# A change to a kernel

A Trainium2 kernel in raw Bass. Each change is traced through the code before it is run; then its result is given, and at the end why.

## The inputs

From the reference program:

~~~python
D_MODEL = 1024
BATCH = 1
SEQ = 1024
DEPTH = 1
HEAD_DIM = 64
QBLK = 128
RMS_EPS = 1e-6
NEG = -1e30
FORCE = 1e30
A_HEADS = 4
A_QK = HEAD_DIM // 2
A_V = HEAD_DIM
B_HEADS = 4
B_KV = 2
B_WINDOW = 128
C_HEADS = 8
C_KV = 2
CMP_LEN = 32
CMP_STRIDE = 16
CMP_HID = 128
SLC_LEN = 64
SLC_TOPN = 8
SLC_QBLK = 64
C_WINDOW = 512
A_W = A_HEADS * A_V
B_W = B_HEADS * HEAD_DIM
C_W = C_HEADS * HEAD_DIM
D_MIX = A_W + B_W + C_W
KV_B = B_KV * HEAD_DIM
KV_C = C_KV * HEAD_DIM
N_GATES = 3 * C_HEADS
SPLIT_SIZES = (A_W, A_W, A_W, A_W, B_W, KV_B, KV_B, B_W, C_W, KV_C, KV_C, KV_C, KV_C, KV_C, KV_C, N_GATES, C_W)
IN_COLS = 4 * A_W + 2 * B_W + 2 * KV_B + 2 * C_W + 6 * KV_C + N_GATES
kernel_name = 'hybrid_diffattn_swa_nsa_parallel_heads'
_drawn_inputs = setup_inputs
def setup_inputs(seed: int = 0) -> dict:
    key = jax.random.key(seed)
    ks = jax.random.split(key, 17)
    f32 = jnp.float32
    nrm = lambda k, shape, sc: jax.random.normal(k, shape, dtype=f32) * sc
    return {
        'x': nrm(ks[0], (BATCH, SEQ, D_MODEL), 1.0),
        'norm_w': 1.0 + nrm(ks[1], (DEPTH, D_MODEL), 0.02),
        'w_in': nrm(ks[2], (DEPTH, D_MODEL, IN_COLS), D_MODEL ** -0.5),
        'w_out': nrm(ks[3], (DEPTH, D_MIX, D_MODEL), D_MIX ** -0.5),
        'diff_lq1': nrm(ks[4], (DEPTH, A_QK), 0.1),
        'diff_lk1': nrm(ks[5], (DEPTH, A_QK), 0.1),
        'diff_lq2': nrm(ks[6], (DEPTH, A_QK), 0.1),
        'diff_lk2': nrm(ks[7], (DEPTH, A_QK), 0.1),
        'diff_subln': 1.0 + nrm(ks[8], (DEPTH, A_V), 0.02),
        'sinks': nrm(ks[9], (DEPTH, B_HEADS), 1.0),
        'cmp_pe_k': nrm(ks[10], (DEPTH, CMP_LEN, HEAD_DIM), 0.1),
        'cmp_pe_v': nrm(ks[11], (DEPTH, CMP_LEN, HEAD_DIM), 0.1),
        'cmp_wk1': nrm(ks[12], (DEPTH, CMP_LEN * HEAD_DIM, CMP_HID), (CMP_LEN * HEAD_DIM) ** -0.5),
        'cmp_wk2': nrm(ks[13], (DEPTH, CMP_HID, HEAD_DIM), CMP_HID ** -0.5),
        'cmp_wv1': nrm(ks[14], (DEPTH, CMP_LEN * HEAD_DIM, CMP_HID), (CMP_LEN * HEAD_DIM) ** -0.5),
        'cmp_wv2': nrm(ks[15], (DEPTH, CMP_HID, HEAD_DIM), CMP_HID ** -0.5),
        'final_norm': 1.0 + nrm(ks[16], (D_MODEL,), 0.02),
    }
def setup_inputs(seed=0):
    import zlib
    import numpy as np
    out = dict(_drawn_inputs(seed))
    spreads = {}
    factors = {'norm_w': 4.959,
     'diff_lq1': 4.69,
     'diff_lk1': 5.856,
     'diff_lq2': 8.0,
     'diff_lk2': 8.0,
     'diff_subln': 8.0,
     'sinks': 8.0,
     'cmp_pe_k': 8.0,
     'cmp_pe_v': 4.816,
     'cmp_wk1': 3.094,
     'cmp_wk2': 3.08,
     'final_norm': 2.86}
    for name, (base, spread) in spreads.items():
        noise = np.random.default_rng([zlib.crc32(name.encode()), seed]).standard_normal(out[name].shape)
        drawn = base * np.exp(spread * noise) if base else spread * noise
        out[name] = jnp.asarray(drawn.astype(out[name].dtype))
    for name, factor in factors.items():
        out[name] = (out[name] * factor).astype(out[name].dtype)
    return out
~~~

## The kernel

This version passes the check below. Parts that the changes do not touch are left out, as marked.

~~~python
from contextlib import ExitStack
import numpy as np
import concourse.bass as bass
from concourse import mybir
F32 = mybir.dt.float32
F32R = mybir.dt.float32r
F16 = mybir.dt.float16
BF16 = mybir.dt.bfloat16
I32 = mybir.dt.int32
ALU = mybir.AluOpType
ACT = mybir.ActivationFunctionType
AX = mybir.AxisListType
P = 128
D = 1024
S = 1024
KT = D // P
NT = S // P
HD = 64
A_QK = 32
EPS = 1e-6
NEG = -1e30
BIG = 3e38
TINY = 2.0 ** -126
PSCALE = 2.0 ** 14
A_H, B_H, C_H, KV = 4, 4, 8, 2
RC = C_H // KV
# ... lines 27 to 29 left out
BW = 256
NCMP = 63
SEL_T = 4
NSLC = 16
CPL = 16
# ... lines 35 to 41 stand in the diff
    return 2.0 ** (-2.0 * (h + 1))
def score_layout(n_tiles):
# ... lines 44 to 51 left out
    def __init__(self, eng, sem, start=0):
        self.eng, self.sem, self.start, self.n = eng, sem, start, 0
# ... lines 54 to 57 left out
class Ring:
    def __init__(self, nc, ctx, hi, lo):
        self.raw = ctx.enter_context(nc.sbuf_tensor("w_raw", [P, KT, P], F32))
        self.hi, self.lo = hi, lo
        self.stage = ctx.enter_context(nc.sbuf_tensor("staged", [P, 2, HALF], F32))
class FillSignals:
    def __init__(self, nc, ctx):
        def sem(name):
            return ctx.enter_context(nc.semaphore(name))
        self.loaded, self.high, self.low = sem("fill_loaded"), sem("fill_high"), sem("fill_low")
        self.done, self.tanh, self.copied = sem("fill_done"), sem("fill_tanh"), sem("fill_copied")
        self.stored = [sem(f"fill_stored{i}") for i in range(2)]
        self.loads, self.stores = 1, FIRST_OF["diff"]
        self.splits = self.halves = self.tanhs = 0
class Filler:
    def __init__(self, nc, sig, ring, w_feat, xh, xl, banks, first, last, feat_dram, gate_dram):
        self.nc, self.ring, self.w, self.xh, self.xl, self.banks = nc, ring, w_feat, xh, xl, banks
        self.first, self.last, self.feat, self.gate = first, last, feat_dram, gate_dram
        self.halves = 2 * (last - first)
        self.sig, self.loads, self.splits, self.before, self.tanhs = sig, sig.loads, sig.splits, sig.halves, sig.tanhs
        self.stores = 16 * sig.stores
# ... lines 79 to 85 left out
    def load(self, sp, j):
        if not self.has(j):
            return
        sp.wait_ge(self.sig.low, self.splits + j - 1)
        sp.dma_start(self.ring.raw[:, :, :], self.w[self.first + j]).then_inc(self.sig.loaded, 16)
    def split_high(self, act, j):
        if not self.has(j):
            return
        act.wait_ge(self.sig.loaded, 16 * (self.loads + j - 1))
        if j >= 2:
            act.wait_ge(self.sig.done, self.before + 2 * (j - 1))
        self.nc.scalar.copy(self.ring.hi[:, (self.first + j) % 2, :, :], self.ring.raw[:, :, :]).then_inc(self.sig.high, 1)
    def split_low_on_vector(self, dve, j):
        if not self.has(j):
            return
        s = (self.first + j) % 2
        dve.wait_ge(self.sig.high, self.splits + j)
        self.nc.vector.tensor_tensor(self.ring.lo[:, s, :, :], self.ring.raw[:, :, :],
                                     self.ring.hi[:, s, :, :].bitcast(F32), ALU.subtract).then_inc(self.sig.low, 1)
    def split_low(self, pool, j):
# ... lines 106 to 109 left out
        self.nc.gpsimd.tensor_tensor(self.ring.lo[:, s, :, :], self.ring.raw[:, :, :],
                                     self.ring.hi[:, s, :, :].bitcast(F32), ALU.subtract).then_inc(self.sig.low, 1)
        pool.wait_ge(self.sig.low, self.splits + j)
    def project(self, pe, u, ks):
        j, h = u // 2, u % 2
        s = (self.first + j) % 2
        bank = self.banks[u % len(self.banks)]
        cols = slice(HALF * h, HALF * h + HALF)
        for k in ks:
            if k == 0 and h == 0 and j >= 1:
                pe.wait_ge(self.sig.low, self.splits + j)
            if k == 0 and u >= len(self.banks):
                pe.wait_ge(self.sig.copied, self.before + u + 1 - len(self.banks))
            a, b = self.ring.hi[:, s, k, :], self.ring.lo[:, s, k, :]
            self.nc.tensor.matmul(bank[:, :], a, self.xh[:, k, cols], start=(k == 0), stop=False)
            self.nc.tensor.matmul(bank[:, :], a, self.xl[:, k, cols], start=False, stop=False)
            mm = self.nc.tensor.matmul(bank[:, :], b, self.xh[:, k, cols], start=False, stop=(k == KT - 1))
            if k == KT - 1:
                mm.then_inc(self.sig.done, 1)
    def copy_out(self, act, u, scale=1.0):
        act.wait_ge(self.sig.done, self.before + u + 1)
        act.wait_ge(self.sig.stored[u % 2], self.stores + 16 * (u // 2))
        self.nc.scalar.activation(self.ring.stage[:, u % 2, :], self.banks[u % len(self.banks)][:, :], ACT.Copy,
                                  scale=scale).then_inc(self.sig.copied, 1)
    def gate_tanh(self, act, u):
        act.wait_ge(self.sig.done, self.before + u + 1)
        act.wait_ge(self.sig.stored[u % 2], self.stores + 16 * (u // 2))
        self.nc.scalar.activation(self.ring.stage[:, u % 2, :], self.banks[u % len(self.banks)][:, :], ACT.Tanh,
                                  scale=0.5).then_inc(self.sig.tanh, 1)
# ... lines 139 to 143 left out
    def store(self, sp, u):
        c, h = self.first + u // 2, u % 2
        to = self.feat[c] if c < GATE else self.gate[c - GATE]
        sp.wait_ge(self.sig.copied, self.before + u + 1)
        sp.dma_start(to[:, HALF * h:HALF * h + HALF], self.ring.stage[:, u % 2, :]).then_inc(self.sig.stored[u % 2], 16)
    def wait_stored(self, sp):
        for i in range(2):
            sp.wait_ge(self.sig.stored[i], self.stores)
    def finish(self, sp):
        for i in range(2):
# ... lines 154 to 173 stand in the diff
    V_BOUND, V_LEAST = D / 2.0 ** 30, 1e-19
    with ExitStack() as ctx:
        def sb(name, shape):
            return ctx.enter_context(nc.sbuf_tensor(name, shape, F32))
        def sem(name):
            return ctx.enter_context(nc.semaphore(name))
        wr = sb("slab_raw_x_turned_c_weights", [P, XS * D])
        xt = [yr[:, i, :] for i in range(XS)] + [wr[:, D * i:D * (i + 1)] for i in range(XS)]
        raws = [by_k(flat(ya[:, :, :])[:, 0:KT * WA]), by_k(wr[:, 0:KT * WB])]
        highs = [by_k(ring.hi[:, :, :, :].rearrange("p a k n -> p (a k n)")), by_k(flat(stacks[:, 0:4, :])[:, 0:KT * WB])]
        lows = [by_k(ring.lo[:, :, :, :].rearrange("p a k n -> p (a k n)")), by_k(flat(stacks[:, 4:8, :])[:, 0:KT * WB])]
# ... lines 185 to 210 left out
        left, right = sem("feat_left_copied"), sem("feat_right_copied")
        f_out = sig.stored
# ... lines 213 to 219 stand in the diff
            return t[:, KT // 2 * h:KT // 2 * (h + 1), :]
        def columns(t, i):
# ... lines 222 to 232 left out
        def firsts(q):
            return sum(1 + s for s, _ in TILES[0:q])
# ... lines 235 to 241 left out
        def _(sp):
# ... lines 243 to 253 left out
            def load_chunk(c):
                if c >= 1:
                    sp.wait_ge(f_low, c)
                sp.dma_start(ring.raw[:, :, :], w_feat[c]).then_inc(f_in if c <= LAST else sig.loaded, 16)
            def store(c):
                for h, copied in ((0, left), (1, right)):
                    sp.wait_ge(copied, c + 1)
                    sp.dma_start(feat_dram[c, :, HALF * h:HALF * h + HALF], ring.stage[:, h, :]).then_inc(f_out[h], 16)
# ... lines 262 to 287 left out
            for i in range(4):
                sp.dma_start(lam_in[:, i, :], lams[i:i + 1, :].partition_broadcast(P)).then_inc(consts_in, 16)
            sp.dma_start(qsc[:, :], query_scale).then_inc(consts_in, 16)
# ... lines 291 to 306 stand in the diff
                        for g in range(KV):
                            src = feat_dram[KWKC + g, HD:P, :] if kv == 0 else feat_dram[VC, HD * g:HD * (g + 1), :]
# ... lines 309 to 314 stand in the diff
                act.wait_ge(weighted, i + 1)
                nc.scalar.copy(columns(xh, i), turned(i)).then_inc(x_high, 1)
# ... lines 317 to 320 left out
            def roots(j):
# ... lines 322 to 325 left out
                nc.scalar.activation(pair(rs, j), pair(ss, j), ACT.Sqrt, scale=1.0 / D, bias=epsc[:, 0:1]).then_inc(squares, 1)
            def size(v, s, at, to):
                act.wait_ge(low, 2 * s + 2)
                act.wait_ge(zeroed, 6)
                part = raws[s][:, :, at:to]
                nc.scalar.activation(part, part, ACT.Square, scale=nmax[:, 0:1], accum_out=wsq[:, v:v + 1]).then_inc(w_sized, 1)
            def value_inverses():
                act.wait_ge(w_spread, 1)
                nc.scalar.activation(vscale[:, 1, :], spread, ACT.Sqrt, scale=V_BOUND).then_inc(w_sized, 1)
            def value_scales(j):
                act.wait_ge(v_scaled, 1)
                act.wait_ge(r_set, j + 1)
                for i in (2 * j, 2 * j + 1):
                    nc.scalar.activation(rv[:, i, :], vscale[:, 0, :], ACT.Copy, scale=rs[:, i:i + 1]).then_inc(rv_set, 1)
# ... lines 340 to 347 left out
            def split_chunk(c):
# ... lines 349 to 353 left out
                nc.scalar.copy(ring.hi[:, c % 2, :, :], ring.raw[:, :, :]).then_inc(f_high, 1)
            def first_part(s, i):
# ... lines 356 to 358 left out
                for v, at, out in value_parts(s, i, 0):
                    nc.scalar.activation(out, by_head(nat[q % 4], at, out.shape[1]), ACT.Copy,
                                         scale=rv[:, i, v:v + 1]).then_inc(v_first, 1)
            def evacuate(c):
                act.wait_ge(f_done, 2 * c + 1)
                if c >= 1:
                    act.wait_ge(f_out[0], 16 * c)
                nc.scalar.copy(ring.stage[:, 0, :], tp[2 * c % 4][:, :]).then_inc(left, 1)
# ... lines 367 to 393 left out
            for i in range(3, NT):
# ... lines 395 to 404 left out
                if i % 2 == 1 and i + 1 < NT:
# ... lines 406 to 419 stand in the diff
                        act.wait_ge(c_unit, kv + 1)
# ... lines 421 to 427 stand in the diff
                    for g in range(KV):
                        act.wait_ge(second_done, g + 2)
# ... lines 430 to 436 stand in the diff
            def x_low_part(i):
                dve.wait_ge(x_high, i + 1)
                nc.vector.tensor_tensor(columns(xl, i), turned(i), columns(xh, i).bitcast(F32), ALU.subtract).then_inc(x_low, 1)
            def normed_low_part(i):
                dve.wait_ge(n_high, i + 1)
                nc.vector.tensor_tensor(columns(xl, i), turned(i), columns(xh, i).bitcast(F32), ALU.subtract).then_inc(n_low, 1)
# ... lines 443 to 451 left out
            def split(s, h):
                dve.wait_ge(high, 2 * s + h + 1)
                nc.vector.tensor_tensor(half(lows[s], h), half(raws[s], h), half(highs[s], h).bitcast(F32),
                                        ALU.subtract).then_inc(low, 1)
# ... lines 456 to 459 left out
            def split_chunk(c):
                dve.wait_ge(f_high, c + 1)
                nc.vector.tensor_tensor(ring.lo[:, c % 2, :, :], ring.raw[:, :, :], ring.hi[:, c % 2, :, :].bitcast(F32),
                                        ALU.subtract).then_inc(f_low, 1)
# ... lines 464 to 472 left out
            def evacuate(c):
                dve.wait_ge(f_done, 2 * c + 2)
                if c >= 1:
                    dve.wait_ge(f_out[1], 16 * c)
                nc.vector.tensor_copy(ring.stage[:, 1, :], tp[(2 * c + 1) % 4][:, :]).then_inc(right, 1)
# ... lines 478 to 504 left out
            def keys_and_values():
# ... lines 506 to 516 left out
                for n, (g, part) in enumerate(halves):
                    dve.wait_ge(vrested, len(halves) + n + 1)
# ... lines 519 to 556 left out
            for c in range(LAST):
                if c == WITH_HIDDEN - 1:
                    dve.wait_ge(consts_in, 16 * 9)
# ... lines 560 to 577 stand in the diff
        def _(pool):
            def weigh(i):
# ... lines 580 to 592 left out
            weigh(3)
            for i in range(NT):
# ... lines 595 to 604 stand in the diff
                pe.wait_ge(w_sized, NV)
                pe.wait_ge(zeroed, 5)
# ... lines 607 to 629 left out
                mm.then_inc(done, 1)
            def features(c):
# ... lines 632 to 637 stand in the diff
                    if c == 1 and h == 0:
                        pe.wait_ge(v_scaled, 1)
# ... lines 640 to 648 left out
            def compress():
# ... lines 650 to 653 left out
                for kv in range(2):
# ... lines 655 to 659 left out
                    mm.then_inc(hidden, 1)
            def second_layer():
                pe.wait_ge(c_unit, KV + 1)
                nc.tensor.matmul(kp[:, 0:NC2], w2ks[:, :], z[:, 0, :], start=True, stop=True).then_inc(second_done, 1)
                pe.wait_ge(c_unit, KV + 2)
                for g in range(KV):
                    for part in range(2):
                        mm = nc.tensor.matmul(vp[g][HD * part:HD * part + NCMP, 0:HD], z[:, 1, NCMP * g:NCMP * (g + 1)],
                                              w2vs[:, :], start=True, stop=True)
                    mm.then_inc(second_done, 1)
# ... lines 670 to 674 left out
                if s == 0 and i >= 2:
                    spread_rstd(i)
# ... lines 677 to 684 stand in the diff
    before = [0]
    for r in runs:
        before.append(before[-1] + len(r))
    return runs, before
def transpose_run(pe, nc, dst, src, run, first, ident):
    for j, kt in enumerate(run):
        c = (kt - first) * P
        mm = nc.tensor.transpose(dst[:, j, :], src[:, c:c + P], ident[:, :])
    return mm
def values_run(nc, out, ph, pl, run, v_of_tile, opens, closes, parts=2):
    for j, kt in enumerate(run):
        v = v_of_tile(kt)
        for part in range(parts):
            nc.tensor.matmul(out, ph[:, j, :], v[:, part, :], start=(opens and j == 0 and part == 0), stop=False)
        for part in range(parts - 1):
            mm = nc.tensor.matmul(out, pl[:, j, :], v[:, part, :], start=False,
# ... lines 701 to 707 stand in the diff
    LOADS = 4
    PS, GS = 3, 4
    K = 3 * A_QK
    LEAD = 2
    with ExitStack() as ctx:
        def sb(name, shape, dt):
            return ctx.enter_context(nc.sbuf_tensor(name, shape, dt))
# ... lines 715 to 720 stand in the diff
        ptl = sb("a_probsT_low", [P, GS, 4, P], F16)
        nmax = sb("a_negated_max", [P, 2 * PS], F32)
        sums = sb("a_sums", [P, 2 * PS], F32)
        sc = [ctx.enter_context(nc.psum_tensor(f"a_scores{i}", [P, S], F32)) for i in range(2)]
# ... lines 725 to 727 left out
        raw_in = [sem(f"a_raw_in{i}") for i in range(2)]
        stack_high, q_ready, k_ready = sem("a_stack_high"), sem("a_queries_ready"), sem("a_keys_ready")
        scored, biased, exped = sem("a_scored"), sem("a_biased"), sem("a_exped")
        chain, mixed = sem("a_chain"), sem("a_mixed")
        turned, t_high, t_low = sem("a_turned"), sem("a_turned_high"), sem("a_turned_low")
# ... lines 733 to 745 stand in the diff
        @block.sync
        def _(sp):
# ... lines 748 to 754 stand in the diff
                    sp.dma_start(raw_of(j)[A_QK * band:A_QK * (band + 1), :], src).then_inc(raw_in[j % 2], 16)
            fill.wait_stored(sp)
            load_raw(LOADS)
            load_raw(LOADS + 1)
            for u in range(LEAD):
                fill.store(sp, u)
            fill.load(sp, 2)
            for n in range(UN):
                h, pos = n // NT, n % NT
# ... lines 764 to 778 stand in the diff
                nc.scalar.activation(dst[:, 2 * (h % 2) + m, :], raw_of(j), ACT.Copy,
                                     scale=A_QK ** -0.5 / slope4(h) if kind == 0 else 1.0).then_inc(stack_high, 1)
            def exponential(n, m):
# ... lines 782 to 784 left out
                nc.scalar.activation(pr[:, s, 0:w], pr[:, s, 0:w], ACT.Exp, scale=-1.0, bias=nmax[:, s:s + 1],
                                     accum_out=sums[:, s:s + 1]).then_inc(exped, 1)
            def high_part(n):
                for r, run in enumerate(runs[n]):
# ... lines 789 to 793 left out
                    nc.scalar.activation(pth[:, g % GS, 0:k, :], tp[g % 2][:, 0:k, :], ACT.Copy,
                                         scale=PSCALE).then_inc(t_high, 1)
            def write_out(h):
                act.wait_ge(valued, before[NT * (h + 1)])
# ... lines 798 to 820 stand in the diff
        @block.vector
# ... lines 822 to 834 stand in the diff
                w = len(tiles[n]) * P
                at = score_layout(len(tiles[n]))[0]
# ... lines 837 to 843 left out
                nc.vector.tensor_tensor_reduce(out=pr[:, s, 0:w], in0=sc[m][:, at:at + w], in1=bias[:, S - w:S],
                                               scale=-slope4(h), scalar=BIG, op0=ALU.add, op1=ALU.min,
                                               accum_out=nmax[:, s:s + 1]).then_inc(biased, 1)
            def mix(n):
# ... lines 848 to 852 left out
                mc.link(nc.vector.tensor_tensor(both, both, coef, ALU.mult))
# ... lines 854 to 856 left out
            def low_part(n):
                for r, run in enumerate(runs[n]):
                    g = before[n] + r
                    dve.wait_ge(t_high, g + 1)
                    k = len(run)
                    nc.vector.scalar_tensor_tensor(out=ptl[:, g % GS, 0:k, :], in0=tp[g % 2][:, 0:k, :], scalar=PSCALE,
# ... lines 863 to 868 stand in the diff
            mix(0)
            for m in range(2):
                add_bias(1, m)
            for n in range(UN):
                h, pos = n // NT, n % NT
                if n + 2 < UN:
                    add_bias(n + 2, 0)
                low_part(n)
                if n + 1 < UN:
                    mix(n + 1)
                if n + 2 < UN:
                    add_bias(n + 2, 1)
                if pos in range(1, LOADS, 2) and h + 1 < A_H:
# ... lines 882 to 896 stand in the diff
                for at, key, w in score_layout(max(qt + 1, 2))[1]:
                    mm = nc.tensor.matmul(sc[m][:, at:at + w], qs[:, s, qt * P:(qt + 1) * P], ks[:, s, key:key + w],
                                          start=True, stop=True)
                mm.then_inc(scored, 1)
            def turn(n):
                pe.wait_ge(mixed, n + 1)
                for r, run in enumerate(runs[n]):
# ... lines 904 to 907 left out
            def values(n):
# ... lines 909 to 911 left out
                for r, run in enumerate(runs[n]):
                    g = before[n] + r
# ... lines 914 to 933 stand in the diff
def swa_phase(nc, sig, feat_dram, gate_dram, w_feat, xh, xl, ring, stacks, vbs, vscale, yr, ident, dist_swa, sinks):
    UN = B_H * NT
    RB = B_H // KV
    tiles = [list(range(max(n % NT - 1, 0), n % NT + 1)) for n in range(UN)]
    LOADS = 1 + RB
    SS, TS, GS = 2, 2, 4
    LEAD = 2
    yb = yr[:, 0:2, :].rearrange("p a n -> p (a n)").rearrange("p (t d) -> p t d", t=NT)
    with ExitStack() as ctx:
        def sb(name, shape, dt):
            return ctx.enter_context(nc.sbuf_tensor(name, shape, dt))
        def sem(name):
            return ctx.enter_context(nc.semaphore(name))
        raw = sb("b_raw", [P, LOADS, S], F32)
        qs, kh, kl = stacks[:, 0:B_H, :], stacks[:, B_H:B_H + KV, :], stacks[:, B_H + KV:B_H + 2 * KV, :]
# ... lines 949 to 957 left out
        sc = [ctx.enter_context(nc.psum_tensor(f"b_scores{i}", [P, 512], F32)) for i in range(SS)]
# ... lines 959 to 961 left out
        raw_in = [sem(f"b_raw_in{i}") for i in range(LOADS)]
        bias_in, sink_in = sem("b_bias_in"), sem("b_sink_in")
        stack_high, stack_ready = sem("b_stack_high"), sem("b_stack_ready")
# ... lines 965 to 967 left out
        fill = Filler(nc, sig, ring, w_feat, xh, xl, fb, FIRST_OF["swa"], FIRST_OF["cmp"], feat_dram, gate_dram)
# ... lines 969 to 971 left out
        def half_at(n):
            return LEAD + n // NT, range(n % NT, n % NT + 1)
        def ends_half(n):
            return n % NT == NT - 1
        def split_at(n):
            return {2: 2, 2 * NT + 1: 3}.get(n)
# ... lines 978 to 1005 left out
            def stack(j):
                c, i = j // LOADS, j % LOADS
                act.wait_ge(raw_in[i], 32 * (c + 1))
                if i == 0:
                    nc.scalar.copy(kh[:, c, :], raw[:, i, :]).then_inc(stack_high, 1)
                else:
                    h = RB * c + i - 1
                    nc.scalar.activation(qs[:, h, :], raw[:, i, :], ACT.Copy,
                                         scale=HD ** -0.5 / slope4(h)).then_inc(stack_high, 1)
# ... lines 1015 to 1049 left out
            def stack(j):
                c, i = j // LOADS, j % LOADS
                dve.wait_ge(stack_high, j + 1)
                if i == 0:
                    nc.vector.tensor_tensor(kl[:, c, :], raw[:, i, :], kh[:, c, :].bitcast(F32),
                                            ALU.subtract).then_inc(stack_ready, 1)
                else:
                    h = RB * c + i - 1
                    low = qs[HD:P, h, :]
                    nc.vector.scalar_tensor_tensor(out=low, in0=raw[HD:P, i, :], scalar=HD ** -0.5 / slope4(h),
                                                   in1=low.bitcast(F32), op0=ALU.mult, op1=ALU.subtract).then_inc(stack_ready, 1)
# ... lines 1061 to 1149 left out
    LEAD = 2
    yc = yr[:, 2:6, :].rearrange("p a n -> p (a n)").rearrange("p (t d) -> p t d", t=NT)
    qs, gate = stacks, glog
# ... lines 1153 to 1156 left out
        def sem(name):
            return ctx.enter_context(nc.semaphore(name))
        raw = sb("s_raw", [P, 2, S], F32)
# ... lines 1160 to 1177 left out
        raw_in = [sem(f"s_raw_in{i}") for i in range(2)]
        stack_high, q_ready = sem("s_stack_high"), sem("s_queries_ready")
# ... lines 1180 to 1182 left out
        fill = Filler(nc, sig, ring, w_feat, xh, xl, fb, FIRST_OF["cmp"], CHUNKS, feat_dram, gate_dram)
# ... lines 1184 to 1186 left out
        def split_at(h):
            return h // 2 + 2 if h % 2 == 0 else None
# ... lines 1189 to 1216 left out
            def stack(j):
                act.wait_ge(raw_in[j % 2], 32 * (j // 2 + 1))
                if j == C_H:
                    act.wait_ge(sig.done, fill.before + fill.halves - 2)
                dst = qs[:, j, :] if j < C_H else khw
                nc.scalar.copy(dst, raw[:, j % 2, :]).then_inc(stack_high, 1)
# ... lines 1223 to 1339 left out
            def stack(j):
                pool.wait_ge(stack_high, j + 1)
                if j < C_H:
                    low = qs[HD:P, j, :]
                    nc.gpsimd.tensor_tensor(low, raw[HD:P, j % 2, :], low.bitcast(F32), ALU.subtract).then_inc(q_ready, 1)
                else:
                    nc.gpsimd.tensor_tensor(klw, raw[:, j % 2, :], khw.bitcast(F32), ALU.subtract).then_inc(q_ready, 1)
                pool.wait_ge(q_ready, j + 1)
# ... lines 1348 to 1402 left out
    UN = C_H * HU
# ... lines 1404 to 1407 left out
    runs, before = softmax_chunks(tiles)
# ... lines 1409 to 1414 left out
    LAST = UN // NT - 1
    SPLIT_AT = (GU + 9, GU + 25, 6 * HU + 5)
# ... lines 1417 to 1420 left out
    qs, gate = stacks, glog
# ... lines 1422 to 1424 left out
        def sem(name):
            return ctx.enter_context(nc.semaphore(name))
# ... lines 1427 to 1443 left out
        raw_in = [sem(f"n_raw_in{i}") for i in range(2)]
        consts_in, masked = sem("n_consts_in"), sem("n_bias_masked")
        stack_high, k_ready = sem("n_stack_high"), sem("n_keys_ready")
# ... lines 1447 to 1587 left out
            def stack(j):
                pool.wait_ge(raw_in[j % 2], 32 * ((j + 1) // 2))
                if j >= 2:
                    pool.wait_ge(scored, GU - NT if j % 2 == 0 else GU)
                nc.gpsimd.tensor_copy(kh[j % 2], raw[:, j % 2, :]).then_inc(stack_high, 1)
                pool.wait_ge(stack_high, j)
                nc.gpsimd.tensor_tensor(kl[j % 2], raw[:, j % 2, :], kh[j % 2].bitcast(F32),
                                        ALU.subtract).then_inc(k_ready, 1)
# ... lines 1596 to 1703 left out
def out_phase(nc, x, gate_dram, final_row, out, stored, stacks, ya, yr, ident, raw, wl, gates):
# ... lines 1705 to 1707 left out
    with ExitStack() as ctx:
        def sb(name, shape, dt):
            return ctx.enter_context(nc.sbuf_tensor(name, shape, dt))
        def sem(name):
            return ctx.enter_context(nc.semaphore(name))
# ... lines 1713 to 1836 left out
            def project(i, ks):
                for h in range(2):
                    n = 2 * i + h
                    if n >= 4 and ks[0] == 0:
                        pe.wait_ge(added, n - 3)
                    cols = slice(512 * h, 512 * h + 512)
                    for k in ks:
                        nc.tensor.matmul(acc[n % 4][:, :], yh[:, i % 2, k, :], wh[:, k, cols], start=(k == 0), stop=False)
                        nc.tensor.matmul(acc[n % 4][:, :], yh[:, i % 2, k, :], wl[:, k, cols], start=False, stop=False)
                        mm = nc.tensor.matmul(acc[n % 4][:, :], yl[:, i % 2, k, :], wh[:, k, cols], start=False,
                                              stop=(k == KT - 1))
                    if ks[-1] == KT - 1:
                        mm.then_inc(done, 1)
# ... lines 1850 to 1862 left out
def decoder_trunk(nc, x, x_turned, norm_col, w_feat, w_val_a, w_val_b, w_out, lams, subln, sinks, pe_pairs, cmp_w1, cmp_w2k, cmp_w2v, final_row,
                  identity, dist_full, dist_win, dist_swa, dist_cmp, query_scale, row_valid, force, out):
    feat_dram = nc.dram_tensor("features", (GATE, P, S), F32, kind="Internal").ap()
    gate_dram = nc.dram_tensor("silu_gates", (CHUNKS - GATE, P, S), F32, kind="Internal").ap()
    with ExitStack() as ctx:
        def sb(name, shape, dt, scope=ctx):
            return scope.enter_context(nc.sbuf_tensor(name, shape, dt))
# ... lines 1870 to 1874 left out
        lam_size = sb("lam_size", [P, 1], F32)
# ... lines 1876 to 1878 left out
        out_stored = [ctx.enter_context(nc.semaphore(f"out_stored{i}")) for i in range(4)]
        full_in, win_in = ctx.enter_context(nc.semaphore("bias_full_in")), ctx.enter_context(nc.semaphore("bias_window_in"))
        unsel = sb("not_chosen", [P, KV, SEL_T, NSLC], F32)
        stacks = sb("stacks", [P, 2 * RC, S], F32R)
        ya = sb("branch_a", [P, NT, A_H * HD], F32)
        yr = sb("branches_b_c", [P, 6, S], F32)
# ... lines 1885 to 1889 left out
        with ExitStack() as projected:
# ... lines 1891 to 1894 left out
            with ExitStack() as first:
# ... lines 1896 to 1907 stand in the diff
        raw = sb("keys_and_w_out_raw", [P, 2, S], F32)
        wl = sb("w_out_low", [P, KT, D], F32R)
        gates = sb("gatesT", [P, 2, KT, P], F32)
        nsa_phase(nc, feat_dram, gate_dram, stacks, vbs, vw, ya, yr, ident, vscale, glog, unsel, keys_high, keys_low, raw, wl, gates,
                  lam_size, w_out, full_bias, win_bias, win_in, subln)
        out_phase(nc, x, gate_dram, final_row, out, out_stored, stacks, ya, yr, ident, raw, wl, gates)
def _columns():
    r = np.arange
    qa, ka, va, ga, qb, kb, vb, gb = 0, 256, 512, 768, 1024, 1280, 1408, 1536
    qc, kc, vc, ks, vs, kw, vw, gl, gc = 1792, 2304, 2432, 2560, 2688, 2816, 2944, 3072, 3096
# ... lines 1918 to 1926 left out
def _constants():
# ... lines 1928 to 1937 left out
    swa = bias(d, (d >= 0) & (d < 128))
    block = np.arange(HD)[None, None]
    d = t - (16 * block + 31)
    cmp = bias(d, (d >= 0) & (block < NCMP)).reshape(P, NT * HD)
    scale = np.stack([HD ** -0.5 * np.where(np.arange(P) < HD, 1 / slope8(2 * c), 1 / slope8(2 * c + 1)) for c in range(4)], axis=1).astype(f32)
# ... lines 1943 to 1979 left out
~~~

## The check

Each version is built for the chip and then run in the instruction-level simulator with its race detector on. The run must end, and the outputs must be finite and agree with the reference within bounds. A version can fail by a data race, a semaphore race, a deadlock, NaN or inf, wrong values, a read of memory that it has not written, or a refusal by the build. The simulator fills memory that was never written with NaN and refuses most reads of bytes that still belong to an earlier tile.

## Change 1, to the kernel above

~~~diff
--- before.py
+++ after.py
@@ -35,7 +35,7 @@
 HALF = S // 2
 KWKC, VC, QA, KA, QB, KBKS, QC, GATE = 0, 2, (3, 5), (4, 6), 7, 9, 11, 15
 CHUNKS = 23
-FIRST_OF = {"start": 0, "diff": 7, "swa": 15, "cmp": 18}
+FIRST_OF = {"start": 0, "diff": 5, "swa": 15, "cmp": 18}
 def slope8(h):
     return 2.0 ** -(h + 1)
 def slope4(h):
@@ -154,20 +154,20 @@
             sp.wait_ge(self.sig.stored[i], self.stores + 16 * (self.halves // 2))
 def start_phase(nc, sig, x, x_turned, norm_col, identity, w_val_a, w_val_b, w_feat, feat_dram, w1, w2k, w2v, pe_pairs, ident, xh, xl,
                 ring, stacks, ya, yr, va, vbs, vw, vscale, glog, kch, kcl, vc3, bias, bias_in, dist_full, query_scale, qsc,
-                lams, lam_in, lam, lam_size):
+                lams, lam_in, lam, lam_size, a_raw_in):
     flat = lambda t: t.rearrange("p a n -> p (a n)")
     XS, XN = 4, 2
     by_k = lambda t: t.rearrange("p (k n) -> p k n", k=KT)
     xin = yr[:, XS:XS + XN, :]
     cc = yr[:, 0:2 * KV + 1, :]
     K = 3 * A_QK
-    qs, ks, a_raw = stacks[0:K, 0:4, :], stacks[0:K, 4:8, :], yr[0:K, 0:4, :]
+    a_raw = yr[0:K, 2:6, :]
     WA, WB = 4 * HD, 6 * HD + 3 * C_H
     VW_AT, GL_AT = 4 * HD, 6 * HD
     SLABS, NV = 2, 3
     TILES = [(s, i) for i in (0, 1) for s in (0,)] + [(1, 0), (1, 1)] + [(s, i) for i in range(2, NT) for s in (0, 1)]
     LAST = FIRST_OF["diff"]
-    WITH_HIDDEN, WITH_SECOND = LAST - 2, LAST - 1
+    WITH_HIDDEN = LAST - 1
     NC2 = KV * NCMP
     DATA = (slice(0, NC2), slice(NCMP, NCMP + NC2))
     PE_AT = (NC2, 32)
@@ -213,7 +213,6 @@
         consts_in, cc_in = sem("c_weights_in"), sem("c_pairs_in")
         placed, hidden, c_unit, c_exped = sem("c_pe_placed"), sem("c_hidden_done"), sem("c_hid_biased_then_silu"), sem("c_hid_exp")
         second_done = sem("c_keyed_then_valued")
-        a_raw_in, a_high = sem("a0_raw_in"), sem("a0_stack_high")
         key_high, vrested = sem("c_key_then_value_high"), sem("c_value_rest_then_second")
         block = ctx.enter_context(nc.Block())
         def half(t, h):
@@ -291,16 +290,8 @@
             sp.dma_start(bias[:, :], dist_full).then_inc(bias_in, 16)
             for c in range(LAST):
                 load_chunk(c + 2)
-                if c == WITH_HIDDEN:
-                    sp.wait_ge(hidden, 2)
-                    for h in range(2):
-                        sp.wait_ge(f_out[h], 16 * WITH_HIDDEN)
-                    for j in range(4):
-                        src = feat_dram[(QA, KA)[j % 2][0], A_QK * (j // 2):A_QK * (j // 2 + 1), :]
-                        for band in range(3):
-                            sp.dma_start(a_raw[A_QK * band:A_QK * (band + 1), j, :], src).then_inc(a_raw_in, 16)
                 store(c)
-                if c == VC + 1:
+                if c == VC:
                     for h in range(2):
                         sp.wait_ge(f_out[h], 16 * (VC + 1))
                     for kv in range(2):
@@ -309,6 +300,14 @@
                             group = (KV + 1) * kv + g
                             sp.dma_start(cc[0:HD, group, :], src).then_inc(cc_in, 16)
                             sp.dma_start(cc[HD:P, group, 0:S - 1], src[:, 1:S]).then_inc(cc_in, 16)
+            sp.wait_ge(hidden, 2)
+            for kind, (chunk, _) in enumerate((QA, KA)):
+                for h in range(2):
+                    sp.wait_ge(f_out[h], 16 * (chunk + 1))
+                for m in range(2):
+                    for band in range(3):
+                        sp.dma_start(a_raw[A_QK * band:A_QK * (band + 1), 2 * kind + m, :],
+                                     feat_dram[chunk, A_QK * m:A_QK * (m + 1), :]).then_inc(a_raw_in[kind], 16)
         @block.scalar
         def _(act):
             def x_high_part(i):
@@ -406,14 +405,7 @@
                     value_scales(i // 2 + 1)
             first_part(1, NT - 1)
             normed_high_part(NT - 1)
-            def a_stack(j):
-                act.wait_ge(a_raw_in, 16 * 12)
-                nc.scalar.activation((qs, ks)[j % 2][:, j // 2, :], a_raw[:, j, :], ACT.Copy,
-                                     scale=A_QK ** -0.5 / slope4(0) if j % 2 == 0 else 1.0).then_inc(a_high, 1)
             for c in range(LAST):
-                if c == WITH_SECOND:
-                    for j in range(4):
-                        a_stack(j)
                 split_chunk(c + 1)
                 if c == WITH_HIDDEN:
                     for kv in range(2):
@@ -421,7 +413,8 @@
                         nc.scalar.activation(e[:, kv, :], z[:, kv, :], ACT.Exp, scale=-1.0).then_inc(c_exped, 1)
                     act.wait_ge(placed, 3)
                     nc.scalar.activation(lam[:, 2:4], lam[:, 0:2], ACT.Exp).then_inc(c_exped, 1)
-                if c == WITH_SECOND:
+                evacuate(c)
+                if c == WITH_HIDDEN:
                     act.wait_ge(second_done, 1)
                     act.wait_ge(zeroed, 4)
                     nc.scalar.copy(kch[:, :, 0:NCMP], kp[:, 0:NC2].rearrange("p (g n) -> p g n", g=KV)).then_inc(key_high, 1)
@@ -430,7 +423,6 @@
                         for part_of in range(2):
                             part = slice(HD * part_of, HD * part_of + NCMP)
                             nc.scalar.copy(vc3[part, g, 0, :], vp[g][part, 0:HD]).then_inc(key_high, 1)
-                evacuate(c)
         @block.vector
         def _(dve):
             ch = Chain(dve, inverted)
@@ -560,18 +552,10 @@
                     for kv in range(2):
                         nc.vector.tensor_copy(cc[:, KV, HALF * kv:HALF * kv + 2 * CPL:2], pes[:, kv, :]).then_inc(placed, 1)
                     lam_products()
-                if c == WITH_SECOND:
-                    for j in range(0, 4, 2):
-                        dve.wait_ge(a_high, j + 1)
-                        q_low = qs[A_QK:2 * A_QK, j // 2, :]
-                        nc.vector.scalar_tensor_tensor(out=q_low, in0=a_raw[A_QK:2 * A_QK, j, :],
-                                                       scalar=A_QK ** -0.5 / slope4(0), in1=q_low.bitcast(F32),
-                                                       op0=ALU.mult, op1=ALU.subtract)
                 split_chunk(c + 1)
                 if c == WITH_HIDDEN:
                     hidden_units()
                     lam_weights()
-                if c == WITH_SECOND:
                     keys_and_values()
                 evacuate(c)
         @block.gpsimd
@@ -595,10 +579,6 @@
                 normalise(i)
                 if i + XS < NT:
                     weigh(i + XS)
-            for j in range(1, 4, 2):
-                pool.wait_ge(a_high, j + 1)
-                k_low = ks[2 * A_QK:K, j // 2, :]
-                nc.gpsimd.tensor_tensor(k_low, a_raw[2 * A_QK:K, j, :], k_low.bitcast(F32), ALU.subtract)
         @block.tensor
         def _(pe):
             def spread_sizes():
@@ -632,6 +612,8 @@
                 pe.wait_ge(f_low, c + 1)
                 a, b = ring.hi[:, c % 2, :, :], ring.lo[:, c % 2, :, :]
                 for h, copied in ((0, left), (1, right)):
+                    if c == WITH_HIDDEN and h == 1:
+                        second_layer()
                     if c == 0:
                         pe.wait_ge(n_low, NT // 2 * (h + 1))
                         pe.wait_ge(r_copied, NT)
@@ -677,8 +659,6 @@
             for c in range(LAST):
                 if c == WITH_HIDDEN:
                     compress()
-                if c == WITH_SECOND:
-                    second_layer()
                 features(c)
 def softmax_chunks(tiles_of_unit):
     runs = [chunks_of(t) for t in tiles_of_unit]
@@ -701,7 +681,7 @@
                                   stop=(closes and j == len(run) - 1 and part == parts - 2))
     return mm
 def diff_phase(nc, sig, feat_dram, gate_dram, w_feat, xh, xl, ring, stacks, va, ya, yr, ident, bias, bias_in, qsc,
-               coef):
+               coef, a_raw_in):
     UN = A_H * NT
     tiles = [list(range(QT_ORDER[n % NT] + 1)) for n in range(UN)]
     runs, before = softmax_chunks(tiles)
@@ -715,6 +695,7 @@
         def sem(name):
             return ctx.enter_context(nc.semaphore(name))
         raw = sb("a_raw", [K, 2, S], F32)
+        first_raw = yr[0:K, 2:6, :]
         qs, ks = stacks[0:K, 0:4, :], stacks[0:K, 4:8, :]
         pr = yr[:, 0:2 * PS, :]
         pth = sb("a_probsT_high", [P, GS, 4, P], F16)
@@ -733,13 +714,27 @@
         valued, copied = sem("a_valued"), sem("a_copied")
         fill = Filler(nc, sig, ring, w_feat, xh, xl, [fb], FIRST_OF["diff"], FIRST_OF["swa"], feat_dram, gate_dram)
         block = ctx.enter_context(nc.Block())
+        STEPS = KT * (fill.halves - LEAD)
+        FIRST_RAW = [0, 2, 1, 3]
         def raw_of(j):
-            return raw[:, j % 2, :]
-        def half_at(n):
-            u = LEAD + n // 2
-            return (u, range(4 * (n % 2), 4 * (n % 2) + 4)) if u < fill.halves else None
-        def split_at(n):
-            return (n + 7) // 4 if n % 4 == 1 and n < UN - 4 else None
+            return raw[:, j % 2, :] if j >= LOADS else first_raw[:, FIRST_RAW[j], :]
+        def step_of(n):
+            return STEPS * n // UN
+        def steps_at(n):
+            parts = []
+            for t in range(step_of(n), step_of(n + 1)):
+                u = LEAD + t // KT
+                if not parts or parts[-1][0] != u:
+                    parts.append((u, []))
+                parts[-1][1].append(t % KT)
+            return parts
+        def ended_at(n):
+            return [u for u, ks in steps_at(n) if ks[-1] == KT - 1]
+        def crosses(n):
+            return len(steps_at(n)) > 1
+        SPLIT_AT = {}
+        for j in range(2, fill.halves // 2 + 1):
+            SPLIT_AT[next(n for n in range(1, UN) if step_of(n) >= 2 * KT * (j - 2))] = j
         def scale_of(u):
             c = FIRST_OF["diff"] + u // 2 - QC
             return qsc[:, c:c + 1] if 0 <= c < 4 else 1.0
@@ -748,7 +743,10 @@
             def load_raw(j):
                 h, m, kind = j // LOADS, j % LOADS // 2, j % 2
                 if j >= LOADS + 2:
-                    sp.wait_ge((q_ready, k_ready)[kind], j // 2 - LOADS // 2)
+                    sp.wait_ge((q_ready, k_ready)[kind], j // 2)
+                if h >= A_H // 2:
+                    for i in range(2):
+                        sp.wait_ge(sig.stored[i], fill.stores + 16 * (kind + 1))
                 part = HD * (h % 2) + A_QK * m
                 src = feat_dram[(QA, KA)[kind][h // 2], part:part + A_QK, :]
                 for band in range(3):
@@ -764,15 +762,18 @@
                 j = LOADS * (h + 1) + pos + 1
                 if 1 <= pos <= LOADS and j < LOADS * A_H:
                     load_raw(j)
-                if half_at(n) and n % 2 == 1:
-                    fill.store(sp, half_at(n)[0])
-                if split_at(n):
-                    fill.load(sp, split_at(n) + 1)
+                for u in ended_at(n):
+                    fill.store(sp, u)
+                if n in SPLIT_AT:
+                    fill.load(sp, SPLIT_AT[n] + 1)
         @block.scalar
         def _(act):
             def stack(j):
                 h, m, kind = j // LOADS, j % LOADS // 2, j % 2
-                act.wait_ge(raw_in[j % 2], 48 * (j // 2 - 1))
+                if h == 0:
+                    act.wait_ge(a_raw_in[kind], 96)
+                else:
+                    act.wait_ge(raw_in[j % 2], 48 * (j // 2 - 1))
                 if h >= 2:
                     act.wait_ge(scored, 2 * NT * (h - 1))
                 dst = (qs, ks)[kind]
@@ -798,23 +799,31 @@
                 nc.scalar.copy(ya[:, :, HD * h:HD * (h + 1)],
                                ov[:, :].rearrange("p (q d) -> p q d", q=NT)).then_inc(copied, 1)
             fill.split_high(act, 1)
+            for j in (0, 2):
+                stack(j)
             fill.copy_out(act, 0, scale_of(0))
+            for j in (1, 3):
+                stack(j)
+            fill.copy_out(act, 1, scale_of(1))
             for m in range(2):
                 exponential(0, m)
-            fill.copy_out(act, 1, scale_of(1))
             for n in range(UN):
                 h, pos = n // NT, n % NT
                 if n + 1 < UN:
                     exponential(n + 1, 0)
+                if crosses(n):
+                    for u in ended_at(n):
+                        fill.copy_out(act, u, scale_of(u))
                 high_part(n)
-                if half_at(n) and n % 2 == 1:
-                    fill.copy_out(act, half_at(n)[0], scale_of(half_at(n)[0]))
+                if not crosses(n):
+                    for u in ended_at(n):
+                        fill.copy_out(act, u, scale_of(u))
                 if n + 1 < UN:
                     exponential(n + 1, 1)
                 if pos == 0 and h >= 1:
                     write_out(h - 1)
-                if split_at(n):
-                    fill.split_high(act, split_at(n))
+                if n in SPLIT_AT:
+                    fill.split_high(act, SPLIT_AT[n])
                 if 1 <= pos <= LOADS and h + 1 < A_H:
                     stack(LOADS * (h + 1) + pos - 1)
             write_out(A_H - 1)
@@ -822,13 +831,13 @@
         def _(dve):
             def stack(j):
                 h, m = j // LOADS, j % LOADS // 2
-                dve.wait_ge(stack_high, j + 1 - LOADS)
+                dve.wait_ge(stack_high, (FIRST_RAW[j] if j < LOADS else j) + 1)
                 low = qs[A_QK:2 * A_QK, 2 * (h % 2) + m, :]
                 nc.vector.scalar_tensor_tensor(out=low, in0=raw_of(j)[A_QK:2 * A_QK, :], scalar=A_QK ** -0.5 / slope4(h),
                                                in1=low.bitcast(F32), op0=ALU.mult, op1=ALU.subtract).then_inc(q_ready, 1)
             def stack_keys(j):
                 h, m = j // LOADS, j % LOADS // 2
-                dve.wait_ge(stack_high, j + 1 - LOADS)
+                dve.wait_ge(stack_high, (FIRST_RAW[j] if j < LOADS else j) + 1)
                 low = ks[2 * A_QK:K, 2 * (h % 2) + m, :]
                 nc.vector.tensor_tensor(low, raw_of(j)[2 * A_QK:K, :], low.bitcast(F32), ALU.subtract).then_inc(k_ready, 1)
             def add_bias(n, m):
@@ -863,6 +872,10 @@
                                                    in1=pth[:, g % GS, 0:k, :], op0=ALU.mult,
                                                    op1=ALU.subtract).then_inc(t_low, 1)
             fill.split_low_on_vector(dve, 1)
+            for j in (0, 2):
+                stack(j)
+            for j in (1, 3):
+                stack_keys(j)
             for m in range(2):
                 add_bias(0, m)
             mc = Chain(dve, chain)
@@ -882,15 +895,15 @@
                     stack(LOADS * (h + 1) + pos - 1)
                 if pos in (2, 4) and h + 1 < A_H:
                     stack_keys(LOADS * (h + 1) + pos - 1)
-                if n >= 1 and split_at(n - 1):
-                    fill.split_low_on_vector(dve, split_at(n - 1))
+                if n - 1 in SPLIT_AT:
+                    fill.split_low_on_vector(dve, SPLIT_AT[n - 1])
         @block.tensor
         def _(pe):
             def scores(n, m):
                 h, qt = n // NT, QT_ORDER[n % NT]
-                if n % NT == 0 and m == 0 and h >= 1:
-                    pe.wait_ge(q_ready, LOADS // 2 * h)
-                    pe.wait_ge(k_ready, LOADS // 2 * h)
+                if n % NT == 0 and m == 0:
+                    pe.wait_ge(q_ready, LOADS // 2 * (h + 1))
+                    pe.wait_ge(k_ready, LOADS // 2 * (h + 1))
                 if n >= 1:
                     pe.wait_ge(biased, 2 * (n - 1) + m + 1)
                 s = 2 * (h % 2) + m
@@ -914,20 +927,23 @@
                     pe.wait_ge(t_low, g + 1)
                     values_run(nc, ov[:, HD * qt:HD * (qt + 1)], pth[:, g % GS], ptl[:, g % GS], run,
                                lambda kt: va[:, kt, h, :, :], r == 0, r == len(runs[n]) - 1).then_inc(valued, 1)
+            fill.project(pe, 0, range(KT))
+            fill.project(pe, 1, range(0, 4))
             for m in range(2):
                 scores(0, m)
-            fill.project(pe, 0, range(KT))
-            fill.project(pe, 1, range(KT))
+            fill.project(pe, 1, range(4, KT))
             for m in range(2):
                 scores(1, m)
             for n in range(UN):
                 if n + 2 < UN:
                     scores(n + 2, 0)
-                if half_at(n):
-                    fill.project(pe, *half_at(n))
+                ending, *beginning = steps_at(n)
+                fill.project(pe, *ending)
                 turn(n)
                 if n >= 1:
                     values(n - 1)
+                for part in beginning:
+                    fill.project(pe, *part)
                 if n + 2 < UN:
                     scores(n + 2, 1)
             values(UN - 1)
@@ -1896,12 +1912,13 @@
                 va = sb("values_a", [P, NT, A_H, 2, HD], F16, first)
                 qsc = sb("query_scale", [P, 4], F32, first)
                 lam_in = sb("a_lam_vectors", [P, 4, A_QK], F32, first)
+                a_raw_in = [first.enter_context(nc.semaphore(f"a0_{k}_in")) for k in ("queries", "keys")]
                 lam = sb("a_lam", [P, 8], F32, first)
                 start_phase(nc, sig, x, x_turned, norm_col, identity, w_val_a, w_val_b, w_feat, feat_dram, cmp_w1, cmp_w2k, cmp_w2v,
                             pe_pairs, ident, xh, xl, ring, stacks, ya, yr, va, vbs, vw, vscale, glog, kch, kcl, vc3, full_bias, full_in,
-                            dist_full, query_scale, qsc, lams, lam_in, lam, lam_size)
+                            dist_full, query_scale, qsc, lams, lam_in, lam, lam_size, a_raw_in)
                 diff_phase(nc, sig, feat_dram, gate_dram, w_feat, xh, xl, ring, stacks, va, ya, yr, ident, full_bias, full_in,
-                           qsc, lam[:, 6:8])
+                           qsc, lam[:, 6:8], a_raw_in)
             swa_phase(nc, sig, feat_dram, gate_dram, w_feat, xh, xl, ring, stacks, vbs, vscale, yr, ident, dist_swa, sinks)
             cmp_phase(nc, sig, feat_dram, gate_dram, w_feat, xh, xl, ring, stacks, yr, ident, kch, kcl, vc3, vscale, glog, unsel,
                       dist_cmp, row_valid, force, keys_high, keys_low, win_bias, win_in, dist_win)
~~~

### Trace

1. The hunks in order.
- `FIRST_OF["diff"]` goes from 7 to 5, so chunks 5 and 6 (QA[1], KA[1]) move to the filler of `diff_phase`.
- `start_phase`: `a_raw` becomes `yr[0:K, 2:6, :]`, `LAST` = 5, `WITH_HIDDEN` = 4, and `WITH_SECOND` goes.
- The sync queue loads `cc` at c = 2 and loads `a_raw` after the loop, on `a_raw_in[kind]`.
- Scalar, vector and gpsimd lose the head-0 stacks. Scalar's `evacuate(c)` moves ahead of the key copies.
- Tensor issues `second_layer()` between the halves of chunk 4.
- `diff_phase`: `first_raw`, `steps_at`, `ended_at`, `crosses` and `SPLIT_AT` are new, and `raw_of` changes. Waits on `q_ready`, `k_ready`, `stack_high` and `sig.stored` change, and each engine's loop changes, as do the prologues of scalar, vector and tensor.
- The trunk creates `a_raw_in` in scope `first`.

2. Chunk handover. `load_chunk(c + 2)` reaches chunk 6. Chunks up to 5 signal `f_in`, and chunk 6 signals `sig.loaded`. The start phase splits chunk 5 at c = 4. The filler's j = 1 is chunk 6, and `16 * (self.loads + j - 1)` = 16 with `loads` = 1. `self.stores` = 80, and the start phase makes 5 stores per half, giving 80. Counts agree.

3. Sync queue at c = 2: does `cc` get its data? It reads chunks 0, 1 and VC = 2. The wait `f_out[h] >= 16 * (VC + 1)` = 48 follows `store(2)`. `cc` covers yr slots 0 to 4, formerly x tiles. `store(2)` needs `left >= 3`, which follows `features(0)`, whose `pe.wait_ge(n_low, ...)` covers all eight normalised tiles. One chunk earlier is still late enough.

4. Could `a_raw` land on live data? It covers yr slots 2 to 5. Slots 2 to 4 hold `cc`, read by `compress`. `sp.wait_ge(hidden, 2)` follows its last matmul, and matmuls complete in order. Slot 5 is `xin[:, 1]`, used by the normalisation that precedes `features(0)`. The placement of the hidden units' scratch is left out. The printed lines show no later user of slot 5.

5. Are the waits on `f_out` before those loads clean? QA[0] = 3 asks for 64 while `store(4)` may already be issued. Could early increments of `store(4)` fill the count? The copy of chunk 4 waits `act.wait_ge(f_out[0], 16 * c)` = 64 before `left` reaches 5, and vector does the same for half 1. So `store(4)` begins only after 64 is complete. KA[0] = 4 asks for 80, all of it. This closes the warning of the Trainium skill's DMA page about two transfers sharing a semaphore.

6. Order at c = 4 in the start phase.
- Tensor: `compress`, half 0, `second_layer` (waits `c_unit` 3 and 4), half 1.
- Scalar: `split_chunk(5)`, exponentials, `evacuate(4)` needing `f_done` 9, then `second_done`.
- Vector: `split_chunk(5)`, `hidden_units`, `lam_weights`, `keys_and_values`, `evacuate`.

Half 0 is issued before the second layer, so `f_done` 9 arrives. The hidden units need only the hidden matmuls and the exponentials. `keys_and_values` needs `key_high`, which scalar supplies after `evacuate(4)`. Half 1 comes after `second_layer`, and only vector's last call needs it. No cycle. The PSUM declarations of `kp`, `vp` and `tp` are left out, so aliasing cannot be checked there.

7. Head-0 stacks in `diff_phase`. Each kind has 2 × 3 transfers, 96 counts, matching `act.wait_ge(a_raw_in[kind], 96)`. `FIRST_RAW` = [0, 2, 1, 3] sends j = 0, 1, 2, 3 to slots q0, k0, q1, k1, and the loader's `2 * kind + m` agrees. Scalar issues j = 0, 2, 1, 3, so `stack_high` is 1, 2, 3, 4. Vector waits 1, 2, 3, 4 for j = 0, 2, 1, 3. For j = 4 both sides say 5.

8. `pr` also occupies yr slots 0 to 5. Can a bias write destroy `first_raw`? `add_bias` follows `scored`. `scores(0, 0)` waits `q_ready` 2 and `k_ready` 2, which vector raises after its own reads and after scalar's `stack_high`. All reads of `first_raw` are therefore over before any `pr` write.

9. Later raw loads. `load_raw(j)` for j ≥ 6 waits for j // 2. Slot j % 2 was last used by j − 2, whose completion brings that kind's count to (j − 2) // 2 + 1 = j // 2. Heads wait for 2(h + 1), which matches the new totals.

10. Heads 2 and 3 read chunks 5 and 6 from DRAM. `load_raw(8)` is at n = 3, waiting for stored 96 (u = 0, 1). `load_raw(9)` is at n = 4, waiting for 112 (u = 2, 3). u = 3 ends at n = 3, and sync stores it that trip, after `load_raw(8)`. Could `store(2)`, issued at n = 1, help meet 96 falsely? `copy_out(2)` waits stored[0] ≥ 80 + 16 first, so it cannot. `store(4)` comes at n = 5 and its copy waits 112. Data and counts are ordered.

11. Step table: `halves` = 20, `STEPS` = 144, 4.5 per unit.
- n = 0: steps 0–3, u = 2.
- n = 1: 4–8, u = 2 k 4–7, then u = 3 k 0.
- n = 15: 67–71, u = 10 k 3–7.
- n = 16: 72–75, u = 11 k 0–3.
- n = 31: 139–143, u = 19 k 3–7.

All 18 halves are covered and no list is empty.

12. Single bank `fb`: does u + 1 start before u is copied, or block? At n = 1 tensor finishes u = 2, turns, does `values(0)`, then waits `copied` 3. Scalar copies u = 2 before `high_part(1)` because `crosses(1)`, and that copy needs only the `ending` matmuls, issued before `turn(1)`. At n = 16, u = 11 waits `copied` 11, and scalar copies u = 10 in trip 15 after `high_part(15)`, whose turn is already issued. n = 8 to 9 (u = 6 to 7) and n = 24 to 25 have the same shape. No cycle.

13. `SPLIT_AT` is {1:2, 4:3, 8:4, 11:5, 15:6, 18:7, 22:8, 25:9, 29:10}. Split j needs `done` 2(j − 1), finished at step 16(j − 2), which is before that trip. Vector's low part is in trip n + 1. Chunk j starts at step 16(j − 1): n = 3, 7, 10, 14, 17, 21, 25 and 28 for j = 2 to 9, each later than the low part's trip (2, 5, 9, 12, 16, 19, 23, 26). The last, j = 10, has its low part at trip 30, which exists.

14. Sync blocks in `fill.load` until vector's trip n + 1. Does that trip need something sync has yet to send? At n = 1 it blocks on low 2, and vector's trip 2 needs raw 5, loaded in the prologue. At n = 11 trip 12 needs raw 11, loaded at n = 10. At n = 18 trip 19 needs raw 14, loaded at n = 17. Copies need stores two halves back, over three trips old. It never closes a cycle.

15. Prologue. Scalar: split 1, stacks 0 and 2, copy 0, stacks 1 and 3, copy 1. Tensor: u = 0, u = 1 k 0–3 (waits `copied` 1), `scores(0)`, u = 1 k 4–7. Copy 0 needs only u = 0. The scores need stacks 1 and 3, ahead of copy 1. The scores interleave with an open group in `fb`, but into `sc`. By the Trainium skill's PSUM page `first_mm` clears only its own bank, so the partial sum stays.

16. Weighing. Every printed count, order and buffer reuse closes. What remains is unseen placement in `start_phase` (yr slot 5, and the banks of `kp` and `vp`). The riskiest new access is the load of chunks 5 and 6 from `feat_dram` in the same phase that writes them. It is closed by `sp.wait_ge(sig.stored[i], fill.stores + 16 * (kind + 1))` together with the wait in `copy_out`. The forecast is a pass.

Verdict before the run: it passes the check (chance of passing: 82 in 100).

### Result

The version passed the check. It also gave the right result on a Trainium2 chip.

## Why change 1 passed

A near version deadlocked:

~~~text
DeadlockException: Deadlock detected!
simulate(): machine quiescent with 9 timeline(s) still parked — deadlock:
  Core 0: PE waits for PL, PL waits for ACT, ACT waits for PE.
  Core 0: PE is stuck at I-3037 (EventSemaphore, just before kernel.py:124): fill_low (Sem108) is 3 and must be >= 4. PL I-4388 (TensorTensor, kernel.py:110) would add 1, but comes 3 instructions after I-3920, where PL is stuck; 13 more instructions would add to it.
[cut]
~~~

From that version to this one:

~~~diff
--- before.py
+++ after.py
@@ -735,5 +735,5 @@
         SPLIT_AT = {}
         for j in range(2, fill.halves // 2 + 1):
-            SPLIT_AT[next(n for n in range(UN) if step_of(n) >= 2 * KT * (j - 2)) + 1] = j
+            SPLIT_AT[next(n for n in range(1, UN) if step_of(n) >= 2 * KT * (j - 2))] = j
         def scale_of(u):
             c = FIRST_OF["diff"] + u // 2 - QC
~~~

The easiest place to break is the trip in which each weight chunk's low half is made. Vector makes it at the end of trip n + 1, under `if n - 1 in SPLIT_AT:`, after `add_bias(n + 2, 1)`. Tensor first consumes it in `for part in beginning:` (chunk j = 8, which starts trip 25 at step 112, in `fill.project(pe, *ending)`), and both stand before `scores(n + 2, 1)`. So a chunk needed in trip n must have its low half from a vector trip before n. That rule follows from the code.

`SPLIT_AT[next(n for n in range(1, UN) if step_of(n) >= 2 * KT * (j - 2))] = j` puts the split of j = 4 at 8, hence its low half in vector trip 9. Chunk 4 starts at step 48, in tensor trip 10 (steps 45 to 48).

The near version added 1: split at 9, low half in vector trip 10. Tensor trip 10 then waits for low 4 before `scores(12, 1)`, while vector waits for those scores in `add_bias(12, 1)` ahead of the split. The message reports the tensor side of this: `fill_low` is 3 and must be at least 4.

The message names a Pool `TensorTensor` as the missing increment. `diff_phase` splits on vector, so Pool is likely parked at the block's end and that instruction likely belongs to a later phase.

The trace in hindsight. Step 13 decided it: it lists the low-half trips 2, 5, 9, 12, 16, 19, 23, 26 against first uses 3, 7, 10, 14, 17, 21, 25, 28, and the recount agrees. It did not say why an equal trip would hang; `scores(n + 2, 1)` behind `beginning` is the reason.

Step 14 is false in "over three trips old": u = 6 ends in trip 8 and u = 4 in trip 5, exactly three trips; u = 10 (trip 15) and u = 8 (trip 12) are the same. The conclusion there stands.

Steps 4 and 6 left the scratch in slot 5 and the banks of `kp` and `vp` open, on left-out lines. The simulator's pass settles both for that check, and the chip run gave the right result.

To carry over. When filler work is spread over loop trips by a computed schedule, tabulate for each chunk the trip that makes it and the trip that first uses it, and where they are equal check whether the producer first waits for something the consumer issues after its own wait.
